# A change to a kernel

A Trainium2 kernel in Tile. Each change is traced through the code before it is run; then its result is given, and at the end why.

## The inputs

From the reference program:

~~~python
D_MODEL = 1024
BATCH = 1
SEQ = 256
DEPTH = 2
GRID_W = 64
CTX_LEN = 256
MIX = 256
N_BRANCH = 4
RET_HEADS = 4
RET_HEAD_DIM = MIX // RET_HEADS
CHUNK = 128
POOL_WINDOWS = (2, 4, 8, 16)
POOL_GROUP = MIX // len(POOL_WINDOWS)
FFT_GROUPS = 4
FFT_GROUP_DIM = MIX // FFT_GROUPS
D_FF = -(-8 * D_MODEL // (3 * 256)) * 256
IN_WIDTH = 9 * MIX + N_BRANCH * D_MODEL
ROPE_BASE = 10000.0
EPS = 1e-6
kernel_name = 'hybrid_retention_conv_fourier_pool_dit_block'
_drawn_inputs = setup_inputs
def setup_inputs(seed: int = 0) -> dict:
    key = jax.random.key(seed)
    ks = jax.random.split(key, 16)
    nrm = lambda k, shape, s: jax.random.normal(k, shape, jnp.float32) * s
    base_decay = jnp.asarray(np.log(2.0 ** (5 + np.arange(RET_HEADS)) - 1.0).astype(np.float32))
    return {
        'x': nrm(ks[0], (BATCH, SEQ, D_MODEL), 1.0),
        'c': nrm(ks[1], (BATCH, D_MODEL), 1.0),
        'ctx': nrm(ks[2], (BATCH, CTX_LEN, D_MODEL), 1.0),
        'c_ctx': nrm(ks[3], (D_MODEL,), 1.0),
        'w_mod': nrm(ks[4], (DEPTH, D_MODEL, 6 * D_MODEL), 0.5 * D_MODEL ** -0.5),
        'b_mod': nrm(ks[5], (DEPTH, 6 * D_MODEL), 0.02),
        'norm_g': 1.0 + nrm(ks[6], (DEPTH, 4, D_MODEL), 0.02),
        'w_in': nrm(ks[7], (DEPTH, D_MODEL, IN_WIDTH), D_MODEL ** -0.5),
        'ret_decay': base_decay[None, None, :] + nrm(ks[8], (DEPTH, 2, RET_HEADS), 0.1),
        'conv_w': nrm(ks[9], (DEPTH, 3, MIX), 3 ** -0.5),
        'pool_w': nrm(ks[10], (DEPTH, len(POOL_WINDOWS), POOL_GROUP, POOL_GROUP), POOL_GROUP ** -0.5),
        'pool_scale': 1.0 + nrm(ks[11], (DEPTH, MIX), 0.02),
        'w_branch': nrm(ks[12], (DEPTH, N_BRANCH, MIX, D_MODEL), MIX ** -0.5),
        'w_o': nrm(ks[13], (DEPTH, D_MODEL, D_MODEL), D_MODEL ** -0.5),
        'ffn_w_up': nrm(ks[14], (DEPTH, D_MODEL, 2 * D_FF), D_MODEL ** -0.5),
        'ffn_w_down': nrm(ks[15], (DEPTH, D_FF, D_MODEL), D_FF ** -0.5),
    }
def setup_inputs(seed=0):
    import zlib
    import numpy as np
    out = dict(_drawn_inputs(seed))
    spreads = {}
    factors = {}
    for name, (base, spread) in spreads.items():
        noise = np.random.default_rng([zlib.crc32(name.encode()), seed]).standard_normal(out[name].shape)
        drawn = base * np.exp(spread * noise) if base else spread * noise
        out[name] = __import__('jax').numpy.asarray(drawn.astype(out[name].dtype))
    for name, factor in factors.items():
        out[name] = (out[name] * factor).astype(out[name].dtype)
    return out
~~~

## The kernel

This version passes the check below. Parts that the changes do not touch are left out, as marked.

~~~python
from contextlib import ExitStack
from functools import partial
import concourse.bass as bass
import concourse.tile as tile
from concourse import mybir
from concourse._compat import with_exitstack
F32 = mybir.dt.float32
F32R = mybir.dt.float32r
BF16 = mybir.dt.bfloat16
AF = mybir.ActivationFunctionType
ALU = mybir.AluOpType
AX = mybir.AxisListType
PSUM = bass.MemoryType.PSUM
DRAM = bass.MemoryType.DRAM
P = 128
D = 1024
KC = D // P
SEQ = 256
MIX = 256
HEADS = 4
DH = 64
NBR = 4
DFF = 2816
NF = DFF // P
DEPTH = 2
EPS = 1e-6
LOG2E = 1.4426950408889634
VROW = 528
PIECE = 33
MOD_ORDER = (0, 2, 1, 3, 6, 8, 7, 9, 4, 5, 10, 11)
Q, K, V, G, BG, CG, XV, FU, PU, GATE = 0, 2, 4, 6, 8, 10, 12, 14, 16, 18
KEEP = 4
class Block:
    def __init__(self, src, name, n=1024, split=True, tag=None):
        self.src, self.name, self.n, self.split = src, name, n, split
        self.tag = tag or ("raw" if split else "mraw")
        self.raw = self.hi = self.lo = self.at = None
        self.done = False
class Step:
    def __init__(self, blocks, fn, free=None, tick=True, ahead=2):
        self.blocks, self.fn, self.tick, self.ahead = blocks, fn, tick, ahead
        self.free = blocks if free is None else free
class Weights:
    RAW, RING, SOON = 2, 4, 2
    def __init__(self, nc, raw, ring, steps, start):
        self.nc, self.rawp, self.ring = nc, raw, ring
        self.cutting, self.others = [], []
        for n, st in enumerate(steps):
            for b in st.blocks:
                if b.at is None:
                    b.at = n
                    (self.cutting if b.split else self.others).append(b)
        last = self.others[-1].at + 8
        for i, b in enumerate(self.cutting):
            b.nth = i
            if b.at > last and b.n == 1024 and i % 2:
                b.tag = "mraw"
        self.first = sorted((b for b in self.cutting + self.others if b.at < start), key=lambda b: b.at)
        for i, b in enumerate(self.first):
            b.tag = ("raw", "mraw")[i % 2]
        self.loaded = self.read = self.cut = 0
        self.prior = {"raw": [], "mraw": []}
        self.nth = -1
    def _load(self, b):
        prior = self.prior[b.tag]
        old = prior[-self.RAW] if len(prior) >= self.RAW else None
        if old is not None and not (old.hi is not None if old.split else old.done):
            return False
        n = 1280 if b.tag == "raw" else 1024
        b.raw = self.rawp.tile([P, n], F32, tag=b.tag, name=f"raw_{b.name}")[:, : b.n]
        prior.append(b)
        self.nc.sync.dma_start(b.raw, b.src)
        return True
    def _split(self, b):
        if b.nth >= self.RING and not self.cutting[b.nth - self.RING].done:
            return False
        b.hi = self.ring.tile([P, 1280], F32R, tag="hi", name=f"hi_{b.name}")[:, : b.n]
        b.lo = self.ring.tile([P, 1280], F32R, tag="lo", name=f"lo_{b.name}")[:, : b.n]
        self.nc.scalar.activation(b.hi, b.raw, AF.Copy)
        self.nc.vector.tensor_tensor(b.lo, b.raw, b.hi.bitcast(F32), op=ALU.subtract)
        return True
    def pump(self, step, blocks, ahead):
        if ahead < 0:
            return
# ... lines 85 to 87 left out
        more = True
        while more:
# ... lines 90 to 99 left out
            more = self.split_to(self.nth + ahead) or more
            if not self.first:
                more = self._others(step + self.SOON) or more
        assert all(b.raw is not None and (b.hi is not None or not b.split) for b in blocks)
    def split_to(self, nth):
        more = False
        while self.cut < self.loaded and self.cut <= nth and self._split(self.cutting[self.cut]):
            self.cut, more = self.cut + 1, True
        return more
    def _others(self, step):
        more = False
        while (
            self.read < len(self.others)
            and self.others[self.read].at <= step
            and self._load(self.others[self.read])
        ):
            self.read, more = self.read + 1, True
        return more
@with_exitstack
def kernel_body(ctx: ExitStack, tc: tile.TileContext, a: dict, out: bass.AP):
    ctx.enter_context(tc.manual_schedule())
    nc = tc.nc
    def pool(name, bufs=1, stack=ctx, **kw):
        return stack.enter_context(tc.tile_pool(name=name, bufs=bufs, reuse_waits="tile", **kw))
    cst = pool("cst")
    dram = pool("scr", space=DRAM)
    sm = pool("sm", 4)
    md = pool("md")
    hp = pool("hp")
    rawp = pool("rawp", Weights.RAW)
    ring = pool("ring", Weights.RING)
    ps_a = pool("ps_a", 4, space=PSUM)
    ps_b = pool("ps_b", 3, space=PSUM)
    ps_m = pool("ps_m", 1, space=PSUM)
    banks = {"a": ps_a, "b": ps_b, "m": ps_m}
    def bank(tag, name, shape=None):
        t = banks[tag].tile([P, 512], F32, tag=tag, name=name)
        return t if shape is None else cut(t, shape)
    def cut(t, shape):
        n = 1
        for x in shape:
            n *= x
        t = t[:, :n]
        if len(shape) == 2:
            t = t.rearrange("p (a b) -> p a b", b=shape[1])
        if len(shape) == 3:
            t = t.rearrange("p (a b c) -> p a b c", b=shape[1], c=shape[2])
        return t
    def load(pl, shape, src, name, eng=None, **kw):
        t = pl.tile(shape, F32, name=name, **kw)
        (eng or nc.sync).dma_start(t, src)
        return t
    def split(hi, lo, src):
        nc.scalar.activation(hi, src, AF.Copy)
        nc.vector.tensor_tensor(lo, src, hi.bitcast(F32), op=ALU.subtract)
    def mm3(ps, st, mv, first, last):
        nc.tensor.matmul(ps, lhsT=st[0], rhs=mv[0], start=first, stop=False)
        nc.tensor.matmul(ps, lhsT=st[0], rhs=mv[1], start=False, stop=False)
        nc.tensor.matmul(ps, lhsT=st[1], rhs=mv[0], start=False, stop=last)
    sides = []
    def tick(n=2):
        for g in sides[:n]:
            sides.remove(g)
            if next(g, "end") != "end":
                sides.append(g)
    cin = load(cst, [P, 2, KC], a["c_in"], "cin")
    decp = ExitStack()
    dec = pool("dec", stack=decp, side="right")
    ident = load(cst, [P, P], a["c_ident"], "ident", nc.scalar)
    rd = load(dec, [P, 18], a["ret"], "rd", nc.scalar)
    mhalf = cst.tile([P, 4], F32, name="mhalf")
    nc.vector.memset(mhalf, -0.5)
    two = dec.tile([P, 2 * PIECE], F32, name="two")
    nc.vector.memset(two, 2.0)
    cs = cst.tile([P, KC, 32], F32, name="cs")
    nc.vector.memset(cs, 0.0)
    csig = cst.tile([P, 2, KC], F32, name="csig")
# ... lines 177 to 185 left out
    gscr = dram.tile([DEPTH, P, 512], F32, name="gscr")
    def mod_mm(l, g, k, half, raw):
        if (l, g) not in mods:
            mods[l, g] = bank("m", f"modps{l}{g}")
        ps = mods[l, g]
        for j in range(2):
            q = 2 * half + j
            nc.tensor.matmul(
                ps[32 * q : 32 * q + 32, :],
                lhsT=cs[:, k, :],
                rhs=raw[:, j * 512 : (j + 1) * 512],
                start=(k == 0),
                stop=(k == KC - 1),
            )
    def mod_tiles(l, g):
        return [cst.tile([P, 2, KC], F32, name=f"{n}{l}{g}") for n in ("am", "sh")]
    def mod_cols(l, g, half, tiles, rows):
        pt = bank("b", f"modt{l}{g}{half}", [4, 64])
        hs = slice(64 * half, 64 * half + 64)
# ... lines 205 to 215 left out
    def mod_end(l, g, const):
        if g < 2:
            rows = md.tile([P, 512], F32, tag="rows", name="modrows")
# ... lines 219 to 224 left out
        else:
            rows = md.tile([P, 512], F32, tag="rows", name="grows")
# ... lines 227 to 229 left out
            yield
    def mod_steps(l, g):
        res = []
        for k in range(KC):
            bl = [Block(a["w_mod"][l, g, k, h], f"mod{l}{g}{k}{h}", split=False) for h in range(2)]
            def fn(k=k, bl=bl):
                for h in range(2):
                    mod_mm(l, g, k, h, bl[h].raw)
                if k == KC - 1 and g < 2:
                    end = mod_end(l, g, None)
                    next(end)
                    sides.append(end)
            res.append(Step(bl, fn, tick=False))
        if g == 2:
            const = Block(a["mod_row"][l], f"modrow{l}", split=False)
            res.append(Step([const], lambda: list(mod_end(l, g, const)), tick=False))
        return res
    def gate_row(pl, l, which, s):
        t = pl.tile([P, 2, 512], F32, tag="grow", name=f"grow{l}{which}{s}", bufs=2)
        row = gscr[l, 64 * which + s : 64 * which + s + 1, :]
        nc.sync.dma_start(t, bass.AP(row.tensor, row.offset, [[0, P], [32 * 512, 2], [1, 512]]))
        return t.rearrange("p a b -> p (a b)")
    vscr = [dram.tile([DEPTH * HEADS, VROW], F32, name=f"vscr{i}") for i in range(2)]
    kdec = cst.tile([P, DEPTH, 2, 2, HEADS], F32, name="kdec")
    def decays():
        n = 18
        t = lambda name: dec.tile([P, n], F32, name=name)
        neg, mag, e, den, s, s2, pol, lg = (t(x) for x in ("dneg", "dmag", "de", "dden", "ds", "ds2", "dpol", "dlg"))
        nc.vector.tensor_scalar(neg, rd, -1.0, None, op0=ALU.mult)
        nc.vector.tensor_tensor(mag, neg, rd, op=ALU.min)
        nc.vector.tensor_scalar(mag, mag, LOG2E, None, op0=ALU.mult)
        nc.gpsimd.tensor_tensor(e, two[:, :n], mag, op=ALU.pow)
        yield
        nc.vector.tensor_scalar(den, e, 2.0, None, op0=ALU.add)
        nc.vector.reciprocal(den, den)
        nc.vector.tensor_tensor(s, e, den, op=ALU.mult)
        nc.vector.tensor_tensor(s2, s, s, op=ALU.mult)
        nc.vector.tensor_scalar(pol, s2, 1.0 / 19.0, None, op0=ALU.mult)
        for c in (17, 15, 13, 11, 9, 7, 5, 3):
            nc.vector.scalar_tensor_tensor(pol, pol, 1.0 / c, s2, op0=ALU.add, op1=ALU.mult)
            if c in (15, 5):
                yield
        nc.vector.scalar_tensor_tensor(pol, pol, 1.0, s, op0=ALU.add, op1=ALU.mult)
        nc.vector.tensor_scalar(neg, rd, 0.0, None, op0=ALU.min)
        nc.vector.scalar_tensor_tensor(lg, pol, -2.0, neg, op0=ALU.mult, op1=ALU.add)
        nc.vector.tensor_scalar(lg, lg, LOG2E, None, op0=ALU.mult)
        yield
        y = dec.tile([P, 2 * PIECE], F32, name="dy")
        nc.vector.tensor_scalar(y, e12[:, 0, :], lg[:, 0:1], None, op0=ALU.mult)
        nc.vector.scalar_tensor_tensor(y, e12[:, 1, :], lg[:, 1:2], y, op0=ALU.mult, op1=ALU.add)
        ky = dec.tile([P, DEPTH, 2, 2, HEADS], F32, name="dky")
        for l in range(DEPTH):
            for jt in range(2):
                for d in range(2):
                    c0 = 2 + (l * 2 + d) * HEADS
                    nc.vector.tensor_scalar(
                        ky[:, l, jt, d, :], lg[:, c0 : c0 + HEADS], kexp[:, jt, d : d + 1], None, op0=ALU.mult
                    )
        v = dec.tile([P, 2 * PIECE], F32, name="dv")
        kf = ky.rearrange("p a b c d -> p (a b c d)")
        nc.gpsimd.tensor_tensor(kdec.rearrange("p a b c d -> p (a b c d)"), two[:, :32], kf, op=ALU.pow)
        yield
        nc.gpsimd.tensor_tensor(v, two, y, op=ALU.pow)
        yield
        for i in range(2):
            nc.sync.dma_start(
                vscr[i].rearrange("a (b c) -> (a b) c", c=PIECE), v[:, i * PIECE : (i + 1) * PIECE]
            )
    def square(src, acc):
        junk = sm.tile([P, 512], BF16, tag="junk", name="junk", bufs=1)
        nc.scalar.activation(junk, src, AF.Square, scale=1.0 / 32.0, accum_out=acc)
    def rstd2(ss):
        ms = sm.tile([P, 1], F32, tag="ms", name="ms")
        nc.vector.tensor_scalar(ms, ss[:, 0:1], ss[:, 1:2], EPS, op0=ALU.add, op1=ALU.add)
        r = sm.tile([P, 1], F32, tag="rs", name="rs")
        nc.gpsimd.tensor_tensor(r, ms, mhalf[:, 0:1], op=ALU.pow)
        return r
    def pair(name):
        return sm.tile([P, 2], F32, tag="ss", name=name, bufs=6)
    halves = [slice(0, 512), slice(512, 1024)]
    cuts = []
    def cut_lows():
        while cuts:
            lo, f, hi = cuts.pop(0)
            nc.vector.tensor_tensor(lo, f, hi.bitcast(F32), op=ALU.subtract)
    def modulate(todo, s, am, sh, h, end):
        sl = slice(s * SEQ, (s + 1) * SEQ)
        fs = []
        for n, (k, src) in enumerate(todo):
            f = sm.tile([P, SEQ], F32, tag="hf", name="hf", bufs=4)
            sc, b = am[:, s, k : k + 1], sh[:, s, k : k + 1]
            if n % 2:
                nc.scalar.activation(f, src, AF.Identity, scale=sc, bias=b)
            else:
                nc.vector.tensor_scalar(f, src, sc, b, op0=ALU.mult, op1=ALU.add)
            fs.append(f)
        cut_lows()
        for (k, _), f in zip(todo, fs):
            nc.scalar.activation(h[0][k][:, sl], f, AF.Copy)
            cuts.append((h[1][k][:, sl], f, h[0][k][:, sl]))
        if end:
            cut_lows()
    def new_h(T, name):
        return [
            [hp.tile([P, T], F32R, tag=f"h{x}{k}", name=f"{name}{x}{k}") for k in range(KC)]
            for x in ("hi", "lo")
        ]
    xs = {}
    right = {}
    class Chain:
        def __init__(self, l, which, s, acc, ptag, hnext):
            self.l, self.which, self.s, self.acc, self.ptag, self.hnext = l, which, s, acc, ptag, hnext
            self.ts = (2 * s, 2 * s + 1)
            self.last = l == DEPTH - 1 and which == 1
            self.prod, self.rs, self.grow = {}, {}, None
        def load(self):
            self.grow = gate_row(right["g"], self.l, self.which, self.s)
        def one(self, t):
            acc = self.acc[t]
            self.prod[t] = right["g"].tile([P, 1024], F32, tag="big", name=f"prod{t}")
            ss = pair("ss")
            for n in range(2):
                square(acc[n], ss[:, n : n + 1])
                nc.vector.tensor_tensor(self.prod[t][:, halves[n]], acc[n], self.grow[:, halves[n]], op=ALU.mult)
            self.rs[t] = rstd2(ss)
# ... lines 355 to 367 left out
        def three(self, t):
            if not self.last:
                nc.vector.tensor_scalar(self.prod[t], xs[t], self.rs[t][:, 0:1], None, op0=ALU.mult)
        def turn(self, k0):
            l, which, s = self.l, self.which, self.s
            am, sh = mods[l, 1] if which == 0 else mods[l + 1, 0]
            todo = []
            for k in (k0, k0 + 1):
                pt = bank(self.ptag, f"xt{l}{which}{s}{k}")[:, :SEQ]
                for i, t in enumerate(self.ts):
                    nc.tensor.transpose(
                        pt[:, i * P : (i + 1) * P], self.prod[t][:, k * P : (k + 1) * P], ident
                    )
                todo.append((k, pt))
            modulate(todo, s, am, sh, self.hnext(), k0 == KC - 2)
        def norms(self, ts):
            return [partial(f, t) for f in (self.one, self.two, self.three) for t in ts]
        def turns(self):
            return [partial(self.turn, k0) for k0 in range(0, KC, 2)]
    def staged(fns, wait=0):
        for _ in range(wait):
            yield
        for f in fns:
            f()
            yield
    ACC = {0: "aa", 1: "aa", 2: "bb", 3: "bm"}
    def doer(steps):
        def do(*fns):
            steps.append(Step([], lambda: [f() for f in fns], tick=False))
        return do
    def tail(steps, bl, fn, nt, chains, eager, before=None):
        do = doer(steps)
# ... lines 400 to 420 left out
    def mixer(l, h, hnext, start=None):
        T = 512 if l == 0 else 256
        NS = T // SEQ
        NT = T // P
        ptag = ["b"]
        outer, early, late = ExitStack(), ExitStack(), ExitStack()
        P_ = {}
        steps = []
        def rt(tag, shape, name, bufs=1):
            n = 1
            for x in shape:
                n *= x
            return cut(P_["t"].tile([P, n], F32, tag=tag, name=name, bufs=bufs), shape)
        def ot(shape, name):
            return cut(P_["o"].tile([P, T + 32], F32, tag="o", name=name), shape)
        br, fix = [], {}
        vt = []
        do, at = doer(steps), partial
        def begin():
            bp = pool(f"br{l}", stack=outer)
            P_["m"] = pool(f"mg{l}", 2 if l == 0 else 4, stack=outer)
            P_["t"] = pool(f"rt{l}", stack=early)
            P_["o"] = pool(f"op{l}", 5 if l == 0 else 4, stack=early)
            for i in range(NBR):
                br.append([[bp.tile([P, T], F32R, name=f"br{l}{i}{c}{x}") for c in range(2)] for x in range(2)])
            t = P_["t"]
            vt.extend(rt(f"v{s}", [2, HEADS, DH], f"v{l}{s}") for s in range(2))
            fix["kt"] = rt("kt", [2, MIX], f"kt{l}")
            fix["pw"] = t.tile([P, 2, P], F32, name=f"pw{l}")
            nc.vector.memset(fix["pw"], 0.0)
        def fixed():
            t = P_["t"]
            fix["rope"] = load(t, [P, 2, SEQ], a["c_rope"], f"rope{l}")
            fix["fcs"] = load(t, [P, 2 * P], a["c_fd"], f"fcs{l}")
            fix["fcn"] = load(t, [P, 2, 2, SEQ], a["c_fn"], f"fcn{l}")
            for c in range(2):
                for j in range(2):
                    b = slice(j * DH, (j + 1) * DH)
                    nc.sync.dma_start(fix["pw"][b, c, b], a["pool_w"][l, 2 * c + j])
        def proj(blk, name, ps=None, cols=slice(0, T)):
            if ps is None:
                ps = bank(ptag[0], name)[:, :T]
# ... lines 463 to 472 left out
        def center(ps, t):
            v3 = ps.rearrange("p (h d) -> p h d", d=DH)
            vm = sm.tile([P, HEADS], F32, tag="vm", name=f"vm{l}{t}")
            nc.vector.tensor_reduce(vm, v3, axis=AX.X, op=ALU.add)
            nc.vector.scalar_tensor_tensor(
                vt[t // 2][:, t % 2],
                vm.unsqueeze(2).to_broadcast([P, HEADS, DH]),
                -1.0 / DH,
                v3,
                op0=ALU.mult,
                op1=ALU.add,
            )
# ... lines 485 to 499 left out
        qk = {}
        def rotated(blk, isq, c):
            if NS == 1 and not isq:
                name = f"kps{l}{c}"
                rotate(proj(blk, name, bank(ptag[0], name), slice(0, 2 * SEQ)), isq, c)
            else:
                rotate(proj(blk, f"qps{l}{c}"), isq, c)
        def rotate(ps, isq, c):
            n = "q" if isq else "k"
            both = NS == 2 or not isq
            dst = rt(n, [2 * SEQ if both else SEQ], f"{n}{l}{c}", 2)
            raw = rt("rr", [2, SEQ], "roper")
            scale = 0.125 if isq else 1.0
            nc.scalar.activation(raw[:, 0, :], ps[:, :SEQ], AF.Copy, scale=scale)
            if both:
                nc.scalar.activation(dst[:, SEQ:], ps[:, SEQ:], AF.Copy, scale=scale)
            nc.vector.stream_shuffle(raw[:, 1, :], raw[:, 0, :], [(i + 16) % 32 for i in range(32)])
            nc.vector.tensor_tensor(raw, raw, fix["rope"], op=ALU.mult)
            nc.vector.tensor_tensor(dst[:, :SEQ], raw[:, 0, :], raw[:, 1, :], op=ALU.add)
            qk[n, c] = dst
        def g_step(blk, c):
            ps = proj(blk, f"gps{l}{c}")
            gs = rt("g", [T], f"g{l}{c}", 2)
            nc.scalar.activation(gs, ps, AF.Sigmoid)
            nc.vector.tensor_tensor(gs, gs, ps, op=ALU.mult)
            qk["g", c] = gs
            if c == 0:
                sides.append(both())
        def both():
            yield from retention(0)
            yield
            yield from retention(1)
        def vrow(i, hh, at, dims):
            row = vscr[i][l * HEADS + hh : l * HEADS + hh + 1, 0:1]
            return bass.AP(row.tensor, row.offset + at, dims)
        def retention(c):
# ... lines 536 to 599 left out
            def variance(s, ys):
                pv = bank("a", f"var{l}{c}{s}", [2, 2])
                for t in range(2):
                    nc.tensor.matmul(
                        pv[:, t, :], lhsT=ys[:, 0, t * P : (t + 1) * P], rhs=bsel, start=True, stop=True
                    )
                ms = sm.tile([P, 4], F32, tag="vms", name="vms")
                nc.vector.tensor_scalar(ms, pv.rearrange("p a b -> p (a b)"), EPS, None, op0=ALU.add)
                nc.gpsimd.tensor_tensor(ms, ms, mhalf, op=ALU.pow)
                rx = rt("rx", [4, DH], "rx", 2)
                nc.vector.tensor_copy(rx, ms.unsqueeze(2).to_broadcast([P, 4, DH]))
                return rx.rearrange("p a d -> p (a d)")
            def normed(s, ys, rx):
                pr = bank("a", f"yr{l}{c}{s}")[:, :SEQ]
                for t in range(2):
                    ts = slice(t * P, (t + 1) * P)
                    nc.tensor.matmul(pr[:, ts], lhsT=rx[:, ts], rhs=ident, start=True, stop=True)
                gy = ys[:, 1, :]
                nc.vector.tensor_tensor(gy, gy, pr, op=ALU.mult)
                sl = slice(s * SEQ, (s + 1) * SEQ)
                split(br[0][0][c][:, sl], br[0][1][c][:, sl], gy)
# ... lines 621 to 660 left out
        PW = SEQ + 16
# ... lines 662 to 686 left out
            def rest():
                yield
                pm = bank("a", f"pm{l}{c}")[:, :T]
                nc.tensor.matmul(
                    pm, lhsT=fix["pw"][:, c, :], rhs=z.rearrange("p s n -> p (s n)"), start=True, stop=True
                )
                f = ot([T], "pmf")
                nc.scalar.activation(f, pm, AF.Copy, scale=chan[:, l, c, 3:4])
                split(br[3][0][c], br[3][1][c], f)
# ... lines 696 to 698 left out
        def conv_cg(blk, c):
            ps = proj(blk, f"cg{l}{c}")
            cv["c"] = ot([T], "cgs")
            nc.scalar.activation(cv["c"], ps, AF.Copy)
# ... lines 703 to 715 left out
        def conv_bg(blk, c):
            ps = proj(blk, f"bg{l}{c}")
            w = cv["w"]
            nc.vector.tensor_tensor(w, w, ps, op=ALU.mult)
            split(br[1][0][c], br[1][1][c], w)
        def w_in(cb):
            return Block(a["w_in"][l, cb], f"in{l}{cb}")
        def add(fn, cb, *args):
            b = w_in(cb)
            steps.append(Step([b], lambda: fn(b, *args)))
        def add_many(fn, bl):
            steps.append(Step(bl, lambda: fn(bl)))
        def set_tag(t):
            ptag[0] = t
        def v_blocks():
            return [Block(a["w_v"][l, i], f"v{l}{i}") for i in range(2)]
        def qkg_steps(c):
            add(rotated, K + c, False, c)
            add(rotated, Q + c, True, c)
            add(g_step, G + c, c)
        def conv_steps(c):
            add(conv_cg, CG + c, c)
            add(conv_xv, XV + c, c)
            add(conv_bg, BG + c, c)
        mg, merged = {}, {}
        acc = {}
        def gate(blk, m, i):
            ps = proj(blk, f"gate{l}{m}{i}")
            sg = P_["m"].tile([P, T], F32, tag="sg", name="sg", bufs=2)
# ... lines 745 to 749 left out
            if m not in mg:
                mg[m] = P_["m"].tile([P, T], F32, tag="mg", name="mg")
# ... lines 752 to 755 left out
        def close_early():
            drain_sides()
            early.close()
            P_["l"] = pool(f"lt{l}", stack=late)
            if l == 0:
                decp.close()
                xp = pool("xp", side="right")
                right["g"] = pool("gp", 2, side="right")
                for t in range(4):
                    src = a["x"] if t < 2 else a["ctx"]
                    xs[t] = load(xp, [P, D], src[(t % 2) * P : (t % 2 + 1) * P, :], f"xr{t}")
        def merge(m):
            parts = [P_["l"].tile([P, T], F32R, name=f"m{x}{l}{m}") for x in ("h", "l")]
            split(*parts, mg.pop(m))
            merged[m] = parts
        lead = 2 if l == 0 else 3
        GATES = [(m, i) for i in (1, 2, 3, 0) for m in range(lead)]
        GATES += [(m, i) for m in range(lead, KC) for i in (1, 2, 3, 0)]
        NFILL = 2
        seen = {}
        def gate_steps(todo):
            for m, i in todo:
                b = Block(a["w_gate"][l, m, i], f"gt{l}{m}{i}", 1280)
                steps.append(Step([b], lambda b=b, m=m, i=i: gate(b, m, i)))
                seen[m] = seen.get(m, 0) + 1
                if seen[m] == NBR:
                    if m == 0:
                        do(close_early)
                    do(at(merge, m))
        steps.append(Step([], begin, tick=False, ahead=-1 if l == 0 else 2))
        if l == 0:
            vps, kps = {}, {}
            def clear():
                z = rt("rr", [SEQ], "zero").bitcast(BF16)
                nc.vector.memset(z, 0.0)
                for i in range(2):
                    vps[i], kps[i] = bank("a", f"vps{i}", [2, MIX]), bank("a", f"kps{i}")
                    for ps in (vps[i].rearrange("p a b -> p (a b)"), kps[i]):
                        nc.tensor.matmul(ps, lhsT=z[:, :P], rhs=z, start=True, stop=False)
            def v_part(w, half, t):
                ps, ts = vps[t // 2][:, t % 2, :], slice(t * P, (t + 1) * P)
                for i in range(4):
                    k, sl = 4 * half + i, slice(i * MIX, (i + 1) * MIX)
                    mm3(ps, (h[0][k][:, ts], h[1][k][:, ts]), (w.hi[:, sl], w.lo[:, sl]), False, k == KC - 1 and t % 2 == 1)
                if half and t % 2:
                    for j in range(2):
                        center(vps[t // 2][:, j, :], t - 1 + j)
            def k_part(w, half, c, s):
                cols = slice(s * SEQ, (s + 1) * SEQ)
                for i in range(4):
                    k, sl = 4 * half + i, slice(i * MIX + c * P, i * MIX + (c + 1) * P)
                    mm3(kps[c][:, cols], (w.hi[:, sl], w.lo[:, sl]), (h[0][k][:, cols], h[1][k][:, cols]), False, k == KC - 1 and s == 1)
            steps += start(rt, ot, v_part, k_part, fixed, clear)
            for c in range(2):
                do(lambda c=c: rotate(kps[c], False, c))
            for c in range(2):
                add(rotated, Q + c, True, c)
                add(g_step, G + c, c)
            for c in range(2):
                add(fourier, FU + c, c)
                conv_steps(c)
            for c in range(2):
                add(pooling, PU + c, c)
        else:
            do(lambda: set_tag("a"))
            do(fixed)
            conv_steps(0)
            conv_steps(1)
            add(fourier, FU, 0)
            add(fourier, FU + 1, 1)
            gate_steps(GATES[:NFILL])
            do(drain_sides, lambda: set_tag("b"))
            add_many(lambda b: [v_step(b, s) for s in range(2)], v_blocks())
            qkg_steps(0)
            qkg_steps(1)
            for c in range(2):
                add(pooling, PU + c, c)
        def wo(blk, m, ts):
            for t in ts:
                if t not in acc:
                    acc[t] = [bank(ACC[t][n], f"wo{l}{t}{n}") for n in range(2)]
                st = [x[:, t * P : (t + 1) * P] for x in merged[m]]
                for n in range(2):
                    mm3(acc[t][n], st, (blk.hi[:, halves[n]], blk.lo[:, halves[n]]), m == 0, m == KC - 1)
        chains = [Chain(l, 0, s, acc, "ab"[s] if NS == 2 else "b", hnext) for s in range(NS)]
        gate_steps(GATES[NFILL if l else 0 :])
        do(*[c.load for c in chains])
        bl = [Block(a["w_o"][l, m], f"wo{l}{m}") for m in range(KC)]
        tail(steps, bl, lambda b, m, ts: wo(b, m, ts), NT, chains, [(2, 3)] if l == 0 else [(0,), (1,)])
        def close():
            late.close()
            outer.close()
        return steps, close, chains
    def ffn(l, h, hnext, before, chains):
        T = 512 if l == 0 else 256
        NS = T // SEQ
        outer, early, late = ExitStack(), ExitStack(), ExitStack()
        P_ = {}
        sh_, sl_, sc_ = [], [], []
        steps = []
        do, at = doer(steps), partial
        def begin():
            P_["s"] = pool(f"s{l}", stack=outer)
            P_["t"] = pool(f"ft{l}", 2, stack=early)
        pps = {}
        def up_mm(blk, b, cols, tag):
            if b not in pps:
                pps[b] = bank(tag, f"up{l}{b}")[:, :T]
            for k in range(KC):
                sl = slice(k * P, (k + 1) * P)
                mm3(
                    pps[b][:, cols],
                    (blk.hi[:, sl], blk.lo[:, sl]),
                    (h[0][k][:, cols], h[1][k][:, cols]),
                    k == 0,
                    k == KC - 1,
                )
        sgs = {}
        def up_a(f):
            sg = P_["t"].tile([P, T], F32, tag="sg", name="fsg")
            nc.scalar.activation(sg, pps[f], AF.Sigmoid)
            nc.vector.tensor_tensor(sg, sg, pps[f], op=ALU.mult)
            sgs[f] = sg
        def up_u(f):
            sg, u = sgs.pop(f), pps[NF + f]
            sf = P_["t"].tile([P, SEQ], F32, tag="sf", name="sf")
            nc.vector.tensor_tensor(sf, sg[:, :SEQ], u[:, :SEQ], op=ALU.mult)
            if NS == 2:
                sc = P_["s"].tile([P, SEQ], F32, name=f"sc{f}")
                nc.vector.tensor_tensor(sc, sg[:, SEQ:], u[:, SEQ:], op=ALU.mult)
                sc_.append(sc)
            hi = P_["s"].tile([P, SEQ], F32R, name=f"shi{f}")
            lo = P_["s"].tile([P, SEQ], F32R, name=f"slo{f}")
# ... lines 889 to 891 left out
        def up_block(b):
            return Block(a["w_up"][l, b], f"up{l}{b}")
# ... lines 894 to 905 left out
                def fn(f=f, b=b, blk=blk):
                    up_mm(blk, b, ctx_, None)
                    (up_a if b == f else up_u)(f)
# ... lines 909 to 916 left out
                def fn(f=f, b=b, blk=blk):
                    up_mm(blk, b, slice(0, T), "b")
                    (up_a if b == f else up_u)(f)
                steps.append(Step([blk], fn))
        acc, csplit = {}, {}
        def ctx_split(k):
            hi = P_["c"].tile([P, SEQ], F32R, tag="chi", name="chi")
            lo = P_["c"].tile([P, SEQ], F32R, tag="clo", name="clo")
            split(hi, lo, sc_[k])
            csplit[k] = (hi, lo)
        def down(blk, k, ts):
            for t in ts:
                if t not in acc:
                    acc[t] = [bank(ACC[t][n], f"dn{l}{t}{n}") for n in range(2)]
                if t == 2 and k not in csplit:
                    ctx_split(k)
                part = (sh_[k], sl_[k]) if t < 2 else csplit[k]
                st = [x[:, (t % 2) * P : (t % 2 + 1) * P] for x in part]
                for n in range(2):
                    mm3(acc[t][n], st, (blk.hi[:, halves[n]], blk.lo[:, halves[n]]), k == 0, k == NF - 1)
        def mid():
            early.close()
            P_["c"] = pool(f"fc{l}", KEEP, stack=late)
        ends = [Chain(l, 1, s, acc, "ab"[s], hnext) for s in range(NS)]
        do(*[c.load for c in ends])
        if NS == 2:
            do(mid)
        bl = [Block(a["w_down"][l, k], f"dn{l}{k}") for k in range(NF)]
        tail(steps, bl, down, T // P, ends, [] if l == 0 else [(0,), (1,)], ctx_split if NS == 2 else None)
        def close():
            late.close()
            early.close()
            outer.close()
        return steps, close
    def drain_sides():
        while sides:
            tick()
    def weave(steps, extra, first, last):
        res, extra, n, put = [], list(extra), 0, 0
        total = len(extra)
        for st in steps:
            res.append(st)
            if st.blocks and st.tick:
                n += 1
                while extra and put < total * (n - first) / (last - first):
                    res.append(extra.pop(0))
                    put += 1
        assert not extra
        return res
    h = {}
    def get_h(key, T):
        def fn():
            if key not in h:
                h[key] = new_h(T, f"h{key}")
            return h[key]
        return fn
    h0 = get_h(0, 512)()
    def begin(rt, ot, v_part, k_part, fixed, clear):
        xn, xt, steps = {}, [], []
        tiles = mod_tiles(0, 0)
        decay = decays()
        def x_load(t, new):
            src = a["x"] if t < 2 else a["ctx"]
            xn[t] = [new(f"x{t}{n}") for n in range(2)]
            for n in range(2):
                nc.sync.dma_start(xn[t][n], src[(t % 2) * P : (t % 2 + 1) * P, halves[n]])
        def x_norm(ts):
            r = {}
            for t in ts:
                ss = pair("ss0")
                for n in range(2):
                    square(xn[t][n], ss[:, n : n + 1])
                r[t] = rstd2(ss)
            for t in ts:
                for n in range(2):
                    nc.vector.tensor_scalar(xn[t][n], xn[t][n], r[t][:, 0:1], None, op0=ALU.mult)
        def x_turn(s, k0):
            pt = bank("b", f"x0t{s}{k0}", [2, SEQ])
            for j in range(2):
                k = k0 + j
                for i, t in enumerate((2 * s, 2 * s + 1)):
                    src = xn[t][k // 4][:, (k % 4) * P : (k % 4 + 1) * P]
                    nc.tensor.transpose(pt[:, j, i * P : (i + 1) * P], src, ident)
            return pt
        def lat_turn():
            i = len(xt)
            x = rt("qg"[i % 2], [2, SEQ], f"x0s{i}", 2)
            nc.vector.tensor_copy(x, x_turn(0, 2 * i))
            xt.append(x)
        def hidden(s, half):
            for i in (2 * half, 2 * half + 1):
                x = x_turn(1, 2 * i) if s else xt[i]
                modulate([(2 * i + j, x[:, j, :]) for j in range(2)], s, *tiles, h0, i % 2 == 1)
        def mod_first(half, k, blk):
            mod_mm(0, 0, k, half, blk.raw)
            if k == KC - 1:
                hs = slice(64 * half, 64 * half + 64)
                rows = md.tile([P, 512], F32, tag="rows", name="modrows")
                nc.scalar.activation(rows[hs], mods[0, 0][hs], AF.Copy)
                mod_cols(0, 0, half, tiles, rows)
        def add(*fns, blocks=(), free=None):
            steps.append(Step(list(blocks), lambda: [f() for f in fns], free=free, tick=False, ahead=0))
        def mod_step(half, k, *fns):
            b = Block(a["w_mod"][0, 0, k, half], f"mod00{k}{half}", split=False)
            add(partial(mod_first, half, k, b), *fns, blocks=[b])
        def part(fn, half, b, free, *args):
            add(partial(fn, b, half, *args), blocks=[b], free=[b] if free else [])
        vb = [Block(a["w_v"][0, i], f"v0{i}") for i in range(2)]
        kb = [Block(a["w_k0"][i], f"k0{i}") for i in range(2)]
        V_ = lambda half, t: part(v_part, half, vb[half], t == 3, t)
        K_ = lambda half, c, s: part(k_part, half, kb[half], c * s == 1, c, s)
        def more():
            next(decay)
        def ctx_load():
            x_load(2, lambda n: rt("am", [512], n, 3))
            x_load(3, lambda n: rt("ys", [512], n, 2))
        def late():
            weights.split_to(2)
            hidden(0, 1)
            weights.split_to(3)
        add(lambda: [x_load(t, partial(ot, [512])) for t in range(2)])
        steps[-1].ahead = -1
        add(clear, more)
        steps[-1].ahead = -1
        mod_step(0, 0, lambda: x_norm((0, 1)))
        mod_step(0, 1)
        mod_step(0, 2)
        mod_step(0, 3, lat_turn, more)
        mod_step(0, 4, lat_turn, more)
        mod_step(0, 5, lat_turn, more)
        mod_step(0, 6, lat_turn, more, ctx_load)
        mod_step(0, 7, lambda: weights.split_to(0), lambda: hidden(0, 0))
        V_(0, 0)
        V_(0, 1)
        K_(0, 0, 0)
        mod_step(1, 0, lambda: x_norm((2, 3)), more)
        K_(0, 1, 0)
        mod_step(1, 1)
        mod_step(1, 2, lambda: hidden(1, 0))
        V_(0, 2)
        mod_step(1, 3)
        mod_step(1, 4)
        V_(0, 3)
        mod_step(1, 5)
        mod_step(1, 6)
        K_(0, 0, 1)
        mod_step(1, 7, late)
        K_(0, 1, 1)
        for t in range(2):
            V_(1, t)
        add(lambda: hidden(1, 1), fixed)
        for c in range(2):
            K_(1, c, 0)
        for t in (2, 3):
            V_(1, t)
        for c in range(2):
            K_(1, c, 1)
        add(lambda: list(decay))
        return steps
    mix0, end0, ch0 = mixer(0, h0, get_h("m0", 512), begin)
    start = [st.tick for st in mix0].index(True)
    steps = weave(mix0, mod_steps(0, 1) + mod_steps(0, 2) + mod_steps(1, 0), 6, 46)
    class Later:
        def __init__(self, key):
            self.key = key
        def __getitem__(self, i):
            return h[self.key][i]
    ff0, end1 = ffn(0, Later("m0"), get_h("f0", 512), end0, ch0)
    steps += weave(ff0, mod_steps(1, 1) + mod_steps(1, 2), 5, 42)
    mix1, end2, ch1 = mixer(1, Later("f0"), get_h("m1", 256))
    mix1.insert(0, Step([], end1, tick=False))
    steps += mix1
    ff1, end3 = ffn(1, Later("m1"), None, end2, ch1)
    steps += ff1
    weights = Weights(nc, rawp, ring, steps, start)
    for n, st in enumerate(steps):
        weights.pump(n, st.blocks, st.ahead)
        st.fn()
        for b in st.free:
            b.done = True
        if st.tick:
            tick()
    drain_sides()
    end3()
def _layouts(v):
    import numpy as np
    c = np.ascontiguousarray
    d = {"x": c(v["x"][0]), "ctx": c(v["ctx"][0])}
    d["c_in"] = c(np.stack([v["c"][0].reshape(KC, P).T, v["c_ctx"].reshape(KC, P).T], 1))
    wm = v["w_mod"].reshape(DEPTH, KC, P, 12, 512)[:, :, :, list(MOD_ORDER)]
    wm = wm.reshape(DEPTH, KC, P, 3, 2, 2, 512).transpose(0, 3, 1, 4, 2, 5, 6)
    d["w_mod"] = c(wm).reshape(DEPTH, 3, KC, 2, P, 1024)
    b = v["b_mod"].reshape(DEPTH, 6, KC, P)[:, [0, 1, 3, 4]]
    d["b_col"] = c(b.transpose(3, 0, 1, 2))
    d["g_col"] = c(v["norm_g"][:, [0, 2]].reshape(DEPTH, 2, KC, P).transpose(3, 0, 1, 2))
    rows = [v["b_mod"].reshape(DEPTH, 12, 512)[:, [4, 5, 10, 11]], v["norm_g"][:, [1, 3]].reshape(DEPTH, 4, 512)]
    d["mod_row"] = np.repeat(np.concatenate(rows, 2), 32, axis=1)
    wi = v["w_in"].reshape(DEPTH, KC, P, 50, P).transpose(0, 3, 2, 1, 4)
    d["w_in"] = c(wi).reshape(DEPTH, 50, P, 1024)
    wv = v["w_in"][:, :, 512:768].reshape(DEPTH, 2, 4, P, MIX).transpose(0, 1, 3, 2, 4)
    d["w_v"] = c(wv).reshape(DEPTH, 2, P, 1024)
    wk = v["w_in"][0][:, 256:512].reshape(2, 4, P, MIX).transpose(0, 2, 1, 3)
    d["w_k0"] = c(wk).reshape(2, P, 1024)
    wg = d["w_in"][:, GATE:].reshape(DEPTH, NBR, KC, P, 1024).transpose(0, 2, 1, 3, 4)
    wb = v["w_branch"].reshape(DEPTH, NBR, 2, P, KC, P).transpose(0, 4, 1, 3, 2, 5)
    d["w_gate"] = np.concatenate([wg, wb.reshape(DEPTH, KC, NBR, P, 2 * P)], 4)
    d["w_in"] = c(d["w_in"][:, :GATE])
    d["w_o"] = c(v["w_o"]).reshape(DEPTH, KC, P, D)
    wu = v["ffn_w_up"].reshape(DEPTH, KC, P, 2 * NF, P).transpose(0, 3, 2, 1, 4)
    d["w_up"] = c(wu).reshape(DEPTH, 2 * NF, P, 1024)
    d["w_down"] = c(v["ffn_w_down"]).reshape(DEPTH, NF, P, D)
    chan = np.concatenate([v["conv_w"], v["pool_scale"][:, None]], 1)
    d["chan"] = c(chan.reshape(DEPTH, 4, 2, P).transpose(3, 0, 2, 1))
    d["pool_w"] = c(v["pool_w"])
    r = v["ret_decay"]
    byrow = np.repeat(r.transpose(0, 2, 1).reshape(DEPTH * HEADS, 2), 16, axis=0)
    d["ret"] = c(np.concatenate([byrow, np.repeat(r.reshape(1, 16), P, axis=0)], 1))
    return d
def _constants():
# ... lines 1136 to 1168 left out
def kernel(**inputs):
# ... lines 1170 to 1175 left out
    for name, x in feed.items():
        arrays[f"in_{name}"] = x
        args[name] = nc.dram_tensor(f"in_{name}", x.shape, mybir.dt.from_np(x.dtype), kind="ExternalInput").ap()
    out = nc.dram_tensor("out_0", (SEQ, D), F32, kind="ExternalOutput").ap()
# ... lines 1180 to 1184 left out
~~~

## The check

Each version is built for the chip and then run in the instruction-level simulator with its race detector on. The run must end, and the outputs must be finite and agree with the reference within bounds. A version can fail by a data race, a semaphore race, a deadlock, NaN or inf, wrong values, a read of memory that it has not written, or a refusal by the build. The simulator fills memory that was never written with NaN and refuses most reads of bytes that still belong to an earlier tile. Tile gives a tile its slot at its first write; tiles of one tag take their slots in the order in which the code first writes them, while other ready work may be reordered; a deadlock over slots is found when the kernel is built.

## Change 1, to the kernel above

~~~diff
--- before.py
+++ after.py
@@ -30,6 +30,7 @@
 MOD_ORDER = (0, 2, 1, 3, 6, 8, 7, 9, 4, 5, 10, 11)
 Q, K, V, G, BG, CG, XV, FU, PU, GATE = 0, 2, 4, 6, 8, 10, 12, 14, 16, 18
 KEEP = 4
+WARM = 3
 class Block:
     def __init__(self, src, name, n=1024, split=True, tag=None):
         self.src, self.name, self.n, self.split = src, name, n, split
@@ -128,13 +129,16 @@
     hp = pool("hp")
     rawp = pool("rawp", Weights.RAW)
     ring = pool("ring", Weights.RING)
-    ps_a = pool("ps_a", 4, space=PSUM)
-    ps_b = pool("ps_b", 3, space=PSUM)
-    ps_m = pool("ps_m", 1, space=PSUM)
-    banks = {"a": ps_a, "b": ps_b, "m": ps_m}
-    def bank(tag, name, shape=None):
-        t = banks[tag].tile([P, 512], F32, tag=tag, name=name)
+    psum = pool("psum", space=PSUM)
+    banks = {"a": [0, 1, 2, 3], "b": [4, 5, 6], "m": [7]}
+    def bank(tag, name, shape=None, keep=False):
+        i = banks[tag].pop(0)
+        if not keep:
+            banks[tag].append(i)
+        t = psum.tile([P, 512], F32, tag=f"bank{i}", name=name)
         return t if shape is None else cut(t, shape)
+    def keep_not():
+        banks["b"] = [4, 5, 6]
     def cut(t, shape):
         n = 1
         for x in shape:
@@ -784,14 +788,23 @@
                     do(at(merge, m))
         steps.append(Step([], begin, tick=False, ahead=-1 if l == 0 else 2))
         if l == 0:
-            vps, kps = {}, {}
+            vps, kps, qps = {}, {}, {}
             def clear():
                 z = rt("rr", [SEQ], "zero").bitcast(BF16)
                 nc.vector.memset(z, 0.0)
+                yield
                 for i in range(2):
                     vps[i], kps[i] = bank("a", f"vps{i}", [2, MIX]), bank("a", f"kps{i}")
-                    for ps in (vps[i].rearrange("p a b -> p (a b)"), kps[i]):
-                        nc.tensor.matmul(ps, lhsT=z[:, :P], rhs=z, start=True, stop=False)
+                for n in (1, WARM):
+                    for i in range(2):
+                        for ps in (vps[i].rearrange("p a b -> p (a b)"), kps[i]):
+                            for _ in range(n):
+                                nc.tensor.matmul(ps, lhsT=z[:, :P], rhs=z, start=True, stop=False)
+                    yield
+                for i in range(2):
+                    qps[i] = bank("b", f"qps{i}", keep=True)
+                    nc.tensor.matmul(qps[i], lhsT=z[:, :P], rhs=z, start=True, stop=False)
+                yield
             def v_part(w, half, t):
                 ps, ts = vps[t // 2][:, t % 2, :], slice(t * P, (t + 1) * P)
                 for i in range(4):
@@ -800,16 +813,17 @@
                 if half and t % 2:
                     for j in range(2):
                         center(vps[t // 2][:, j, :], t - 1 + j)
-            def k_part(w, half, c, s):
-                cols = slice(s * SEQ, (s + 1) * SEQ)
+            def qk_part(w, half, isq, c, s):
+                cols, ps = slice(s * SEQ, (s + 1) * SEQ), (qps if isq else kps)[c]
                 for i in range(4):
                     k, sl = 4 * half + i, slice(i * MIX + c * P, i * MIX + (c + 1) * P)
-                    mm3(kps[c][:, cols], (w.hi[:, sl], w.lo[:, sl]), (h[0][k][:, cols], h[1][k][:, cols]), False, k == KC - 1 and s == 1)
-            steps += start(rt, ot, v_part, k_part, fixed, clear)
+                    hi, lo = h[0][k][:, cols], h[1][k][:, cols]
+                    mm3(ps[:, cols], (w.hi[:, sl], w.lo[:, sl]), (hi, lo), False, k == KC - 1 and s == 1)
+                if half and s == 1:
+                    rotate(ps, isq, c)
+            steps += start(rt, ot, v_part, qk_part, fixed, clear())
+            do(keep_not)
             for c in range(2):
-                do(lambda c=c: rotate(kps[c], False, c))
-            for c in range(2):
-                add(rotated, Q + c, True, c)
                 add(g_step, G + c, c)
             for c in range(2):
                 add(fourier, FU + c, c)
@@ -971,7 +985,7 @@
             return h[key]
         return fn
     h0 = get_h(0, 512)()
-    def begin(rt, ot, v_part, k_part, fixed, clear):
+    def begin(rt, ot, v_part, qk_part, fixed, clear):
         xn, xt, steps = {}, [], []
         tiles = mod_tiles(0, 0)
         decay = decays()
@@ -1003,10 +1017,13 @@
             x = rt("qg"[i % 2], [2, SEQ], f"x0s{i}", 2)
             nc.vector.tensor_copy(x, x_turn(0, 2 * i))
             xt.append(x)
+        def hidden_part(s, half, i):
+            i += 2 * half
+            x = x_turn(1, 2 * i) if s else xt[i]
+            modulate([(2 * i + j, x[:, j, :]) for j in range(2)], s, *tiles, h0, i % 2 == 1)
         def hidden(s, half):
-            for i in (2 * half, 2 * half + 1):
-                x = x_turn(1, 2 * i) if s else xt[i]
-                modulate([(2 * i + j, x[:, j, :]) for j in range(2)], s, *tiles, h0, i % 2 == 1)
+            for i in range(2):
+                hidden_part(s, half, i)
         def mod_first(half, k, blk):
             mod_mm(0, 0, k, half, blk.raw)
             if k == KC - 1:
@@ -1023,54 +1040,65 @@
             add(partial(fn, b, half, *args), blocks=[b], free=[b] if free else [])
         vb = [Block(a["w_v"][0, i], f"v0{i}") for i in range(2)]
         kb = [Block(a["w_k0"][i], f"k0{i}") for i in range(2)]
+        qb = [Block(a["w_q0"][i], f"q0{i}") for i in range(2)]
         V_ = lambda half, t: part(v_part, half, vb[half], t == 3, t)
-        K_ = lambda half, c, s: part(k_part, half, kb[half], c * s == 1, c, s)
+        K_ = lambda half, c, s: part(qk_part, half, kb[half], c * s == 1, False, c, s)
+        Q_ = lambda half, c, s: part(qk_part, half, qb[half], c * s == 1, True, c, s)
         def more():
             next(decay)
         def ctx_load():
             x_load(2, lambda n: rt("am", [512], n, 3))
             x_load(3, lambda n: rt("ys", [512], n, 2))
         def late():
-            weights.split_to(2)
+            weights.split_to(3)
             hidden(0, 1)
-            weights.split_to(3)
-        add(lambda: [x_load(t, partial(ot, [512])) for t in range(2)])
-        steps[-1].ahead = -1
-        add(clear, more)
+            weights.split_to(5)
+        opening = lambda: next(clear)
+        x_turns = lambda half, i: lambda: hidden_part(1, half, i)
+        add(lambda: [x_load(t, partial(ot, [512])) for t in range(2)], opening, more)
         steps[-1].ahead = -1
         mod_step(0, 0, lambda: x_norm((0, 1)))
         mod_step(0, 1)
-        mod_step(0, 2)
-        mod_step(0, 3, lat_turn, more)
+        mod_step(0, 2, lat_turn, lat_turn)
+        mod_step(0, 3, lat_turn)
         mod_step(0, 4, lat_turn, more)
-        mod_step(0, 5, lat_turn, more)
-        mod_step(0, 6, lat_turn, more, ctx_load)
-        mod_step(0, 7, lambda: weights.split_to(0), lambda: hidden(0, 0))
-        V_(0, 0)
-        V_(0, 1)
+        mod_step(0, 5, more, ctx_load)
+        mod_step(0, 6, more, opening)
+        mod_step(0, 7, lambda: weights.split_to(0), opening, lambda: hidden(0, 0))
+        for t in range(2):
+            V_(0, t)
         K_(0, 0, 0)
-        mod_step(1, 0, lambda: x_norm((2, 3)), more)
         K_(0, 1, 0)
+        mod_step(1, 0, lambda: x_norm((2, 3)), opening, more)
+        Q_(0, 0, 0)
         mod_step(1, 1)
-        mod_step(1, 2, lambda: hidden(1, 0))
+        Q_(0, 1, 0)
+        mod_step(1, 2, x_turns(0, 0))
+        mod_step(1, 3, x_turns(0, 1))
         V_(0, 2)
-        mod_step(1, 3)
+        V_(0, 3)
         mod_step(1, 4)
-        V_(0, 3)
+        K_(0, 0, 1)
         mod_step(1, 5)
+        K_(0, 1, 1)
         mod_step(1, 6)
-        K_(0, 0, 1)
         mod_step(1, 7, late)
-        K_(0, 1, 1)
-        for t in range(2):
-            V_(1, t)
-        add(lambda: hidden(1, 1), fixed)
+        for c in range(2):
+            Q_(0, c, 1)
+        V_(1, 0)
+        add(x_turns(1, 0))
+        V_(1, 1)
+        add(x_turns(1, 1), fixed)
         for c in range(2):
             K_(1, c, 0)
+        for c in range(2):
+            Q_(1, c, 0)
         for t in (2, 3):
             V_(1, t)
         for c in range(2):
             K_(1, c, 1)
+        for c in range(2):
+            Q_(1, c, 1)
         add(lambda: list(decay))
         return steps
     mix0, end0, ch0 = mixer(0, h0, get_h("m0", 512), begin)
@@ -1117,6 +1145,8 @@
     d["w_v"] = c(wv).reshape(DEPTH, 2, P, 1024)
     wk = v["w_in"][0][:, 256:512].reshape(2, 4, P, MIX).transpose(0, 2, 1, 3)
     d["w_k0"] = c(wk).reshape(2, P, 1024)
+    wq = v["w_in"][0][:, :256].reshape(2, 4, P, MIX).transpose(0, 2, 1, 3)
+    d["w_q0"] = c(wq).reshape(2, P, 1024)
     wg = d["w_in"][:, GATE:].reshape(DEPTH, NBR, KC, P, 1024).transpose(0, 2, 1, 3, 4)
     wb = v["w_branch"].reshape(DEPTH, NBR, 2, P, KC, P).transpose(0, 4, 1, 3, 2, 5)
     d["w_gate"] = np.concatenate([wg, wb.reshape(DEPTH, KC, NBR, P, 2 * P)], 4)
~~~

### Trace

1. The diff, hunk by hunk.
- `WARM = 3`: repeat count for zero matmuls.
- PSUM: three pools become one pool `psum` (bufs 1) with tags `bank0`..`bank7`. `bank()` rotates lists by hand, `keep=True` removes a bank from rotation, and `keep_not` resets "b" to [4,5,6].
- `clear` becomes a generator with four yields: memset of `z` (tag "rr"); one zero matmul each on vps/kps; three more each; `qps[0..1]` from "b" with keep.
- `k_part` becomes `qk_part`, writes `qps` or `kps`, and calls `rotate` at `half and s == 1`. The separate rotate steps go and `do(keep_not)` is added.
- `hidden_part` is split out of `hidden`.
- `begin`: blocks `qb`, new `split_to` counts, reordered steps. Touches "raw", "mraw", "hi", "lo", "q", "g", "k", "rr", "am", "ys".
- `_layouts`: `w_q0`.

2. PSUM space. Eight tags of [P,512] fp32 are 2 KiB each, 16 KiB per partition. This equals the old 4+3+1 banks and fills PSUM exactly.

3. Bank rotation for "b", in execution order.
- Four `lat_turn` calls at mod(0,2..4) take 4,5,6,4, leaving [5,6,4]. Each is copied to SBUF at once.
- `mod_first` at mod(0,7) calls `mod_cols`, whose `pt` takes 5, leaving [6,4,5].
- The fourth `opening` at mod(1,0) gives qps0=6 and qps1=4, leaving [5].
- Every later `x_turn(1,·)` and `mod_cols(0,0,1)` uses bank5 alone.
- Does any of them need two banks at once? `hidden_part` takes one bank of shape [2,SEQ] and `modulate` reads it into the "hf" tiles immediately. The rest of `mod_cols` is left out; its printed line takes one bank.
- "a": vps0=0, kps0=1, vps1=2, kps1=3.
- After `keep_not`, `g_step(0)` takes 4, 5 follows. The last readers of qps1 (bank4) and qps0 (bank6) are the activations in `rotate`, emitted in Q_(1,c,1), before `do(keep_not)`. No slot cycle arises.
- After `begin`, "a" and "m" rotate in code order as the tag slots did. "b" restarts at 4, but every earlier "b" tile is already read.

4. Generator count. `opening` is called at step 0, mod(0,6), mod(0,7), mod(1,0): four calls for four yields. vps and kps exist after the second call, before V_(0,0). qps exists after the fourth, before Q_(0,0,0).
`more` is called at step 0, mod(0,4), (0,5), (0,6), (1,0), which is five calls; the old code had six. `decays` has 1+2+1+1+1 = 6 yields, and `list(decay)` runs the rest, including the `vscr` stores, before `g_step` starts retention.

5. Accumulation flags. The Trainium skill, "PSUM — Partial Sum Buffer", states that a first matmul clears the written-bits of its bank and overwrites, and that later ones add where the bit is set. `z` is 256 fp32 bitcast to 512 bf16, so `rhs=z` covers all 512 columns on 128 partitions. Each repeated `start=True` leaves zeros with all bits set. The warm repeats at mod(0,7) precede V_(0,0), so no partial sum is wiped. The two column halves of qps then add onto zero with `False`. `stop` falls at k=7, s=1, on the last matmul into each `kps` and `qps` bank. Repeated `start=True, stop=False` on one bank is new; a builder check on it cannot be read from the printed lines.

6. Tag "rr" (bufs 1). `z` is last read by the qps matmuls at mod(1,0). The next "rr" tile is `raw` in the first `rotate`, at K_(1,0,1), far later. `z` is written by `nc.vector.memset(z, 0.0)` in step 0.

7. Tags "q", "g", "k". `xt` holds q,g,q,g, two slots each. xt0 and xt1 are read in `hidden(0,0)`, xt2 and xt3 in `late`. The `dst` tiles of tag "q" are first written in Q_(1,c,1), after both. Size: `both` is true with NS=2, so 512 elements, as before. `fix["rope"]` is loaded by `fixed` before K_(1,0,0), ahead of the first `rotate`.

8. Are `h0` columns written before each read?
- V_(0,0..1), K_(0,c,0), Q_(0,c,0) read k 0..3, s=0: written by `hidden(0,0)`, which ends with i=1 and `cut_lows`.
- V_(0,2..3), K_(0,c,1), Q_(0,c,1) read k 0..3, s=1: x_turns(0,0) and (0,1) at mod(1,2), (1,3). The second has i=1, so `end` flushes the lows before V_(0,2). `x_norm((2,3))` at mod(1,0) follows `ctx_load` at mod(0,5).
- V_(1,0..1) read k 4..7, s=0: `hidden(0,1)` in `late`, after `mod_first` has written the second half.
- x_turns(1,0) has i=2 and leaves lows pending. V_(1,1) reads tokens 128..255, which are s=0, so it does not need them. x_turns(1,1) has i=3 and flushes them before V_(1,2).

9. Weight ring (4 slots). Order of first use gives nth: v0=0, k0=1, q0=2, v1=3, k1=4, q1=5. `_split` refuses nth≥4 until nth−4 is `done`.
- v0 is done after V_(0,3), k0 after K_(0,1,1), both before `late`. `split_to(5)` can therefore cut 4 and 5 when they are loaded.
- q0 stays live in slot 2 until Q_(0,1,1). Its slot is reused by nth 6, which is guarded by `done`.
- Live at `late`: 2,3,4,5, four tiles, so the ring holds them.

10. Raw slots. `first` alternates tags by position: m00..m07 at 0–7, v0 8, k0 9, m10 10, q0 11, m11..m17 12–18, v1 19, k1 20, q1 21. Each load waits on the block four positions back.
- q0 needs m07 done, true. m11 needs v0 split, true by V_(0,0). m12 needs k0 split; m14 needs q0 split, true after Q_(0,0,0).
- v1 needs m14, k1 needs m15, q1 needs m16 done. All hold by the pump of mod(1,7).
- The loading lines of `pump` are left out. If a block is not yet loaded, `split_to` simply skips it and a later pump cuts it. Step 0 still has `ahead = -1` and no blocks.

11. Layout. `w_q0` takes columns 0:256, which is Q=0 in blocks of 128, reshaped exactly as `w_k0` takes 256:512. `qk_part` slices `i*MIX + c*P` on both. The 0.125 scale is applied in `rotate` through `isq`. `feed` is built in left-out lines of `kernel`.

12. PSUM readers. `rotate` reads `ps` twice on ScalarE after the last matmul. `center` reads vps[0] after V_(1,1) and vps[1] after V_(1,3), each once its group is closed, through the `t % 2` guard.

13. Weighing. No fault follows from the printed lines. The riskiest new access is the reuse of banks 4 and 6 after the kept qps tiles, with bank5 alone in between. It is closed by `do(keep_not)` standing after the steps whose `rotate(ps, isq, c)` read qps. What remains unseen includes `pump`, `mod_cols` and how the builder treats the repeated opening matmuls. The forecast is a pass.

Verdict before the run: it passes the check (chance of passing: 77 in 100).

### Result

The version deadlocked.

~~~text
DeadlockException: Deadlock detected!
Tile wo031_3225 (needed by I-3229, InstMatmult from kernel.py::160) is waiting for a slot of tag 'bank7' of pool 'psum' (bufs=1); all of that tag's slots are held by modps10_2705.
Tile raw_wo06_3266 (needed by I-3267, InstDMACopy from kernel.py::73) is waiting for a slot of tag 'raw' of pool 'rawp' (bufs=2); all of that tag's slots are held by raw_wo04_3198, raw_wo05_3236.
Tile hi_wo04_3262 (needed by I-3264, InstActivation from kernel.py::80) is waiting for a slot of tag 'hi' of pool 'ring' (bufs=4); all of that tag's slots are held by hi_wo00_3094, hi_wo01_3144, hi_wo02_3194, hi_wo03_3232.
If the tiles on a line above must be live at the same time, raise bufs= for their tag or give some of them another tag.
  line 1210, in kernel: with tile.TileContext(nc) as tc:
~~~

## Trying a fix

The message's first line has `wo031` waiting for `bank7`, held by `modps10`. `ACC[3]` is "bm", so `wo031` takes the single "m" bank. `modps10` is written by `mod_steps(1, 0)`, the last of 25 steps woven into mixer 0. `weave` counts steps with blocks and tick, and places the last at n = 46. Before the change, 14 projection steps plus 32 gate steps gave 46, before any `wo` step. The change moved two Q projections into untimed parts, leaving 44, so the weaving ends among `w_o` steps. `wo031` then precedes the last `modps10` matmuls and their copy; the raw and ring lines queue behind it. A repair can restore the order. Shifting both bounds by two does, and keeps every mod step beside its old neighbour. `ff0` keeps its count.

~~~diff
--- before.py
+++ after.py
@@ -1104,5 +1104,5 @@
     mix0, end0, ch0 = mixer(0, h0, get_h("m0", 512), begin)
     start = [st.tick for st in mix0].index(True)
-    steps = weave(mix0, mod_steps(0, 1) + mod_steps(0, 2) + mod_steps(1, 0), 6, 46)
+    steps = weave(mix0, mod_steps(0, 1) + mod_steps(0, 2) + mod_steps(1, 0), 4, 44)
     class Later:
         def __init__(self, key):
~~~

With bounds 4 and 44 the 25th mod step follows the last gate, so `modps10` should be read before `wo031` is first written. The span stays 40, and every insertion keeps its old place. No space is added. The remaining risk is a later fault that the deadlock hid: the hand rotation names one bank where the pools gave any free one, and `ffn` has left-out lines. A pass is more likely than not. Chance of passing: 82 in 100.

The patched version stopped with an error in the simulator.

~~~text
RuntimeError: I-326: start=True matmul into vps0_297 clears the has_written bits of its PSUM bank on partitions 0-127 while an accumulation group is still open there (no stop=True yet): that group's next start=False matmul would overwrite its partial sums instead of accumulating
~~~

### A second try, on top of the first

The deadlock is gone: the build now ends, and the simulator shows a second fault that it hid. The first cause stands. The message names I-326, a `start=True` matmul into `vps0` while a group there is open. In `clear`, `for n in (1, WARM)` issues one opening matmul on each of the four banks, then three more on each after a yield. All carry `start=True, stop=False`, so from the second one on, a group that was never stopped is opened again. Trace step 5 saw only that no real partial sum is wiped, and left this check open. A repair can open each group once. The three later matmuls multiply zeros, so adding them with `start=False` leaves zeros and the set bits. The two `qps` openings occur once each, on fresh tiles.

~~~diff
--- before.py
+++ after.py
@@ -800,5 +800,5 @@
                         for ps in (vps[i].rearrange("p a b -> p (a b)"), kps[i]):
                             for _ in range(n):
-                                nc.tensor.matmul(ps, lhsT=z[:, :P], rhs=z, start=True, stop=False)
+                                nc.tensor.matmul(ps, lhsT=z[:, :P], rhs=z, start=n == 1, stop=False)
                     yield
                 for i in range(2):
~~~

`n == 1` holds only in the first pass, which runs once per bank, so each of `vps` and `kps` has one opening; the `WARM` pass then adds zero to zero over all 512 columns. The closing matmuls at k = 7 are untouched, and `qps` is opened and closed as `kps` was. No tile or order changes. The remaining risk is a fault further on, in moved steps or left-out lines. Chance of passing: 86 in 100.

The patched version passed the check.

The run confirms that bounds 4 and 44 and the `start` flag together pass; the pair was not run on a chip. The bounds cure the deadlock. The flag only quiets the check: with or without it the four banks hold the same zeros and the same set bits before the first real product. No overlap or part of the change is given up. Two counts are off: "places the last at n = 46" should be 45, and the 25th step follows the last gate but one. Deriving the bounds from the step count would also serve.

## Why change 1 failed

Tile frees a slot only after its tile's last access. What protected bank "m" before the change was the unchanged call of `weave`: the last extra needs 24 < 25·(n−6)/40, so n = 45, formerly a gate step. With 44 counted steps ahead of `tail`, n = 44 has placed only 24 extras. The body of `tail` is left out, so that `wo031` is first written before the last `modps10` matmuls is read from the message, not from the printed lines.

The second fault breaks the rule on accumulation groups that the simulator enforces on these matmuls: while a group is open, none of them may open another that covers its bank on the same quadrants. The Trainium skill, "PSUM — Partial Sum Buffer", gives the reason: a first matmul clears the written-bits of the whole bank on its quadrants, so an open group's next matmul overwrites. Before the change each of these banks had one opening. Here all the products are zero and each repeat sets every bit again, so no sum was at stake.

On a chip. The build stops while the instructions are being ordered, so no program exists and nothing reaches a chip.

The trace in hindsight. No step visited `weave`. Step 1 wrote "The separate rotate steps go" without noting that the two Q steps among them carried blocks and ticked, while the K ones did not. Step 3 then closed "m" with "After `begin`, "a" and "m" rotate in code order as the tag slots did." The lists do rotate in code order, but a pool could give any free slot, and the sentence assumed that the code order of the "m" users was unchanged.

Step 13 ranked the reuse of banks 4 and 6 as the riskiest access and missed bank 7. Its opening claim, "No fault follows from the printed lines", was made without a look at `weave`, although it, its bounds and the step count are printed. Step 5 did single out the repeated opening matmuls and step 13 listed them as unseen, yet the forecast stayed a pass; the first run of a patch showed that the simulator refuses them. The patched version keeps the hand rotation of banks, and it passed. The counts in steps 3, 4, 9 and 10 recount correctly.

To carry over. When a change adds or removes steps that a weaving routine counts, recount them against its unchanged constants and find where the last woven step lands. Then check that each slot that the woven steps hold, here the one bank of "m", can be free in code order before the tile that needs it is first written. Do not open a bank again on the same quadrants while a group there is open; a warm-up repeat can add zeros to the open group instead.
